# A change to a kernel

A Trainium2 kernel in Tile for eight cores. Each change is traced through the code before it is run; then its result is given, and at the end why.

## The inputs

From the reference program:

~~~python
D_MODEL = 1024
BATCH = 1
SEQ = 512
DEPTH = 1
HEAD_DIM = 64
NORM_EPS = 1e-6
RWKV_HEADS = 8
RWKV_WIDTH = RWKV_HEADS * HEAD_DIM
LORA_DECAY = 64
LORA_AAA = 64
LORA_GATE = 128
RWKV_COLS = 3 * RWKV_WIDTH + LORA_DECAY + LORA_AAA + LORA_GATE
RWKV_SPLITS = (RWKV_WIDTH, 2 * RWKV_WIDTH, 3 * RWKV_WIDTH,
               3 * RWKV_WIDTH + LORA_DECAY, 3 * RWKV_WIDTH + LORA_DECAY + LORA_AAA)
RWKV_GN_EPS = 64e-5
CONV_WIDTH = 512
CONV_K = 3
CONV_COLS = 3 * CONV_WIDTH
ATTN_GROUPS = ((128, 1), (512, 4), (2048, 16))
HEADS_PER_GROUP = 4
ATTN_HEADS = HEADS_PER_GROUP * len(ATTN_GROUPS)
ATTN_WIDTH = ATTN_HEADS * HEAD_DIM
ATTN_COLS = 3 * ATTN_WIDTH
ATTN_OUT_WIDTH = HEADS_PER_GROUP * HEAD_DIM
ALIBI_MAX_EXP = 8.0
N_BRANCH = 3
GATE_COLS = N_BRANCH * D_MODEL
IN_COLS = RWKV_COLS + CONV_COLS + ATTN_COLS + GATE_COLS
IN_SPLITS = (RWKV_COLS, RWKV_COLS + CONV_COLS, RWKV_COLS + CONV_COLS + ATTN_COLS)
D_FF = ((8 * D_MODEL + 767) // 768) * 256
~~~

The reference program's inputs, by name, type and shape, before any split over the cores:

~~~text
x: bfloat16 [1, 512, 1024]
norm_mix_pre: bfloat16 [1, 1024]
norm_mix_post: bfloat16 [1, 1024]
norm_ffn_pre: bfloat16 [1, 1024]
norm_ffn_post: bfloat16 [1, 1024]
w_in: bfloat16 [1, 1024, 8704]
rwkv_mu: bfloat16 [1, 1792]
rwkv_w0: bfloat16 [1, 512]
rwkv_w_up: bfloat16 [1, 64, 512]
rwkv_a0: bfloat16 [1, 512]
rwkv_a_up: bfloat16 [1, 64, 512]
rwkv_g_up: bfloat16 [1, 128, 512]
rwkv_k_k: bfloat16 [1, 512]
rwkv_k_a: bfloat16 [1, 512]
rwkv_r_k: bfloat16 [1, 8, 64]
rwkv_ln_w: bfloat16 [1, 512]
rwkv_ln_b: bfloat16 [1, 512]
conv_w: bfloat16 [1, 3, 512]
w_branch: bfloat16 [1, 1280, 1024]
w_out: bfloat16 [1, 1024, 1024]
w_ffn_in: bfloat16 [1, 1024, 5632]
w_ffn_out: bfloat16 [1, 2816, 1024]
~~~

## The kernel

This version passes the check below. Parts that the changes do not touch are left out, as marked.

~~~python
import math
import ml_dtypes
import numpy as np
import concourse.bass as bass
from concourse import mybir
from concourse.replica_groups import get_cc_xor_peer_info
BF = mybir.dt.bfloat16
F32 = mybir.dt.float32
ACT = mybir.ActivationFunctionType
OP = mybir.AluOpType
AX = mybir.AxisListType
GROUPS = [list(range(8))]
# ... lines 13 to 31 left out
def _tables():
    bf = ml_dtypes.bfloat16
    i = np.arange(128)
    r, c = i[:, None], i[None, :]
# ... lines 36 to 43 stand in the diff
    tri_e = (r < c).astype(np.float32) - mid
    sel = np.concatenate([1 - mid, mid], 1)
    same = (r % 32 == c % 32).astype(np.float32)
# ... lines 47 to 80 left out
    return cbf, cf, am.astype(bf), aug.astype(bf)
def kernel(tc, ins, outs):
# ... lines 83 to 85 left out
    d_cbf = nc.inline_tensor(t_cbf, "c_bf")
# ... lines 87 to 89 left out
    G, SP = nc.gpsimd, nc.sync
# ... lines 91 to 105 left out
    V, S, T = InOrder(nc.vector), InOrder(nc.scalar), InOrder(nc.tensor)
# ... lines 107 to 109 left out
    with (
        tc.sbuf_pool(name="sb", bufs=1) as sb,
        tc.psum_pool(name="ps", bufs=1) as ps,
    ):
        cur = [sb]
        def mk(shape, dt, name, **kw):
            return cur[0].tile(shape, dt, name=name, **kw)
        def mkp(shape, dt, name, **kw):
            return sb.tile(shape, dt, name=name, **kw)
# ... lines 119 to 139 stand in the diff
        w_lora = mk([128, 8, 256], BF, "w_lora")
        w_rkv = mk([128, 8, 3, 64], BF, "w_rkv")
        w2 = mk([128, 8, 192], BF, "w2")
        NQ = 2
# ... lines 144 to 150 stand in the diff
            (SP if n % 2 else nc.scalar).dma_start(out=gn[n * 8:(n + 1) * 8, :], in_=ins[nm][0].rearrange("(k p) -> k p", p=128))
        SP.dma_start(out=w_lora[:], in_=w_in[0, :, 1536:1792].rearrange("(k p) c -> p k c", p=128))
        pid = SP.partition_id()
# ... lines 154 to 158 left out
        SP.dma_start(out=mu_b[:], in_=ins["rwkv_mu"][:, 0:1536].rearrange("o (n c) -> o n c", n=3)[:, :, bass.ds(pid * 64, 64)]
                     .to_broadcast([128, 3, 64]))
        mu_c = mk([128, 2], BF, "mu_c")
        SP.dma_start(out=mu_c[:], in_=ins["rwkv_mu"][0, 1536:1792].rearrange("(n p) -> p n", n=2))
        ident, sut, sui = cbf[:, 0], cbf[:, 1], cbf[:, 2]
        w_za = mk([128, 128], BF, "w_za")
        G.memset(w_za[:], 0.0)
# ... lines 166 to 170 left out
        cf = mkp([128, 386], F32, "cf")
        SP.dma_start(out=cf[:], in_=d_cf[:, 0:386])
        prm = mk([128, 5, 64], BF, "prm")
        def param(n):
            nm = ["rwkv_k_k", "rwkv_k_a", "rwkv_r_k", "rwkv_ln_w", "rwkv_ln_b"][n]
            src = ins[nm][0] if nm == "rwkv_r_k" else ins[nm][:]
            return SP.dma_start(out=prm[:, n, :], in_=src.to_broadcast([128, 64]))
        param(0)
        param(1)
        mhalf = mkp([128, 4], F32, "mhalf")
        G.memset(mhalf[:], -0.5)
        ones_bf = mkp([128, 128], BF, "ones_bf")
        G.memset(ones_bf[:], 1.0)
        ones_f = mkp([128, 128], F32, "ones_f")
        G.memset(ones_f[:], 1.0)
        H = mk([128, 8, PAD + 512], BF, "H")
        G.memset(H[:, :, 0:PAD], 0.0)
        Z = mk([128, 2, PAD + 512], BF, "Z")
        G.memset(Z[:, :, 0:PAD], 0.0)
        junk = mk([64, 1024], BF, "junk")
        ss0 = mk([64, 2], F32, "ss0")
        S.activation(junk[:, 0:512], x_own[:, 0:512], ACT.Square, accum_out=ss0[:, 0:1])
        V.scalar_tensor_tensor(junk[:, 512:1024], x_own[:, 512:1024], 1.0, x_own[:, 512:1024], OP.mult, OP.mult, accum_out=ss0[:, 1:2])
        identf = mkp([64, 64], F32, "identf")
        V.tensor_copy(out=identf[:], in_=ident[0:64, 0:64])
        tp = bank("A", (128, 8, 64), BF)
        for k in range(8):
            tr(tp[:, k], x_own[:, k * 128:(k + 1) * 128], ident[0:64, 0:64])
# ... lines 199 to 211 left out
        V.tensor_copy(out=gcol[:], in_=gps[:])
# ... lines 213 to 227 left out
        zl = bank("A", (128, 2, 64))
# ... lines 229 to 232 left out
        S.copy(z_own[:], zl[:])
# ... lines 234 to 237 left out
        def warm(n):
            pw = bank("A")
            for _ in range(n):
                mm(pw[:, 0:128], lhsT=ones_bf[:], rhs=ones_bf[:], start=True, stop=True, skip_group_check=True)
        warm(48)
        gsq = mkp([128, 8, 3], BF, "gsq")
        V.tensor_copy(out=gsq[:, :, 0], in_=ones_bf[:, 0:8])
        gsf = mkp([128, 8], F32, "gsf")
        V.tensor_tensor(gsf[:], gcol[:, 8:16], gcol[:, 8:16], OP.mult)
        V.tensor_copy(out=gsq[:, :, 1], in_=gsf[:])
        V.tensor_tensor(gsq[:, :, 2], gsf[:], gsq[:, :, 1], OP.subtract)
        g12 = mkp([128, 8], F32, "g12")
        V.tensor_tensor(g12[:], gcol[:, 8:16], gcol[:, 16:24], OP.mult)
        xsq = mk([128, 8, 64], BF, "xsq")
        G.tensor_tensor(xsq[:], xT[:], xT[:], OP.mult)
        xg = mkp([128, 8, 64], F32, "xg")
        G.tensor_tensor(xg[:], xT[:], gb(2), OP.mult)
        xg1 = mkp([128, 8, 64], F32, "xg1")
        G.tensor_tensor(xg1[:], xT[:], gb(1), OP.mult)
        sA = mkp([TQ, NQ], F32, "sA")
        mu_f = mk([128, 2], F32, "mu_f")
        V.tensor_copy(out=mu_f[:], in_=mu_c[:])
        omu = mk([128, 2], F32, "omu")
        V.tensor_scalar(omu[:], mu_f[:], -1.0, 1.0, OP.mult, OP.add)
        wr_f = w_rkv[:].rearrange("p k n c -> p k (n c)")
        for q in range(2):
            ks = slice(q * 4, q * 4 + 4)
            V.tensor_tensor(w2[:, ks], wr_f[:, ks], mu_b[:].rearrange("p n c -> p (n c)").unsqueeze(1).to_broadcast([128, 4, 192]), OP.mult)
            V.tensor_tensor(wr_f[:, ks], wr_f[:, ks], w2[:, ks], OP.subtract)
        seen = mk([128, 1], BF, "seen")
        seen_i = V.tensor_copy(out=seen[:], in_=H[:, 0, PAD:PAD + 1])
        def late(out_, in_):
            d = SP.dma_start(out=out_, in_=in_)
# ... lines 271 to 277 stand in the diff
        w_att = mk([128, 8, 8, 64], BF, "w_att")
        for s, (sec, g) in enumerate([(0, 0), (0, 1), (0, 2), (1, 1), (1, 2), (2, 0), (2, 1), (2, 2)]):
            late(w_att[:, :, s, :], cols(hd * 64 + (OFF_ATT + sec * 768 + g * 256), 64))
# ... lines 281 to 285 left out
        late(w_gate[:, :, 1, :], cols(pid * 128 + (OFF_GATE + 1024), 128))
        w_conv = mk([128, 8, 2, 64], BF, "w_conv")
        for s, sec in enumerate([1, 0]):
            late(w_conv[:, :, s, :], cols(pid * 64 + (OFF_CONV + sec * 512), 64))
        amask = mk([128, 2, 768], BF, "amask")
        late(amask[:], d_am[bass.ds(jj * 2, 2)].rearrange("q p f -> p q f"))
        aug = mk([12, 1792], BF, "aug")
        late(aug[:], d_aug[bass.ds(pid, 1)].rearrange("o p f -> (o p) f"))
        cvw_b = mk([64, 3], BF, "cvw_b")
        SP.dma_start(out=cvw_b[:], in_=ins["conv_w"][0].rearrange("n c -> c n"))
        for n in (0, 2):
            late(w_gate[:, :, n, :], cols(pid * 128 + (OFF_GATE + n * 1024), 128))
        x_tok = mkp([128, NQ, 256], BF, "x_tok")
        for j in range(4):
            late(x_tok[j * TQ:(j + 1) * TQ], x[0, :, j * 256:(j + 1) * 256].rearrange("(q t) c -> t q c", q=NQ))
        same = mkp([128, 128], F32, "same")
        late(same[:], d_cf[:, 386:514])
        w_br = mkp([128, 10, 1024], BF, "w_br")
        late(w_br[:, 4:10], ins["w_branch"][0, 512:1280].rearrange("(k p) c -> p k c", p=128))
        late(w_br[:, 0:4], ins["w_branch"][0, 0:512].rearrange("(k p) c -> p k c", p=128))
        w_o = mkp([128, 8, 1024], BF, "w_o")
        late(w_o[:], ins["w_out"][0].rearrange("(k p) c -> p k c", p=128))
        def Hc(k, c, sh=0):
            return H[:, k, PAD - sh + c * 128:PAD - sh + (c + 1) * 128]
        def mb(m, n=2):
            return m.unsqueeze(1).to_broadcast([128, n, 128])
        def bc(ap, n=2):
            return ap.unsqueeze(1).to_broadcast([128, n, 64])
        def bc2(ap):
# ... lines 315 to 320 stand in the diff
        def hs_(k):
            return hsel[:, k].rearrange("p a b -> p (a b)")
        q1_ = mk([64, 3, 256], BF, "qT")
        k12 = mk([64, 2, 256], BF, "kT12")
        k0 = mk([64, 512], BF, "kT0")
        xcs = mk([64, 512], F32, "xcs")
        vat = mk([128, 8, 64], BF, "vat")
        yb_s = mk([64, 8, 64], BF, "yb_s")
# ... lines 329 to 331 left out
        gtr = [mkp([128, 8, 64], BF, f"gtr{n}") for n in range(3)]
        def a2a(dst, src, pat, name):
            with tc.collective(replica_groups=GROUPS, shared_outs=[dst[:]], sems=1, stream=name) as cc:
                (rv,) = cc.sems
                inc = cc.remote_dma_broadcast_einops(dst[:], src[:], remote_sem=rv, rearrange=pat)
                cc.wait_inc(rv, inc, acquire=[dst[:]])
        def g_x():
            px = bank("A")
            for k in range(8):
                mm(px[:], lhsT=w_xk[:, k].rearrange("p a b -> p (a b)"), rhs=H[:, k, PAD:], start=k == 0, stop=k == 7)
                yield 512
            yield None
            S.copy(k0[:], px[64:128])
            S.copy(xcs[:], px[0:64])
        def g_qk():
            pq = bank("A", (128, 2, 256))
            for n in range(2):
                for k in range(8):
                    mm(pq[:, n], lhsT=w_att[:, k, 2 * n:2 * n + 2].rearrange("p a b -> p (a b)"), rhs=hs_(k),
                       start=(n == 0 and k == 0), stop=(n == 1 and k == 7))
                    yield 256
            yield None
            S.activation(q1_[:, 0], pq[0:64, 0], ACT.Copy, scale=0.125)
            V.tensor_scalar(q1_[:, 1], pq[64:128, 0], 0.125, None, OP.mult)
            S.activation(q1_[:, 2], pq[0:64, 1], ACT.Copy, scale=0.125)
            S.copy(k12[:, 0], pq[64:128, 1])
            pk = bank("A", (64, 512))
            for k in range(8):
                mm(pk[:, 0:256], lhsT=w_att[:, k, 4], rhs=hs_(k), start=k == 0, stop=k == 7)
                yield 256
            yield None
            S.copy(k12[:, 1], pk[:, 0:256])
        def g_v():
            pv = bank("A", (128, 8, 64))
            for c in range(4):
                for k in range(8):
                    mm(pv[:, c], lhsT=Hc(k, c), rhs=w_att[:, k, 5], start=(c == 0 and k == 0), stop=False)
                    yield 64
            for pp in range(2):
                for k in range(8):
                    mm(pv[:, 4 + 2 * pp:6 + 2 * pp], lhsT=hsel[:, k, pp], rhs=w_att[:, k, 6:8], start=False, stop=(pp == 1 and k == 7))
                    yield 128
            yield None
            S.copy(vat[:], pv[:])
        pes, dgs, rls = [None, None], [None, None], [None, None]
        def g_score(pp):
            sl = slice(pp * 128, (pp + 1) * 128)
            sA = bank("C")
            sB = bank("C")
            for g in range(3):
                n = 512 if g == 0 else 128
                o = sA[:] if g == 0 else sB[:, 128 * g - 128:128 * g]
                kt = k0[:] if g == 0 else k12[:, g - 1, sl]
                ka = aug[:, 768:1280] if g == 0 else aug[:, 1024 + 256 * g + pp * 128:1024 + 256 * g + pp * 128 + 128]
                mo = 0 if g == 0 else 384 + 128 * g
                mm(o, lhsT=ident, rhs=amask[:, pp, mo:mo + n], start=g < 2, stop=False)
                mm(o, lhsT=aug[:, g * 256 + pp * 128:g * 256 + pp * 128 + 128], rhs=ka, start=False, stop=False)
                mm(o, lhsT=q1_[:, g, sl], rhs=kt, start=False, stop=g != 1)
                yield 3 * n
            yield None
            nm = mk([128, 3], F32, f"nm{pp}")
            V.tensor_reduce(nm[:, 0:1], sA[:], AX.X, OP.max, negate=True)
            V.tensor_reduce(nm[:, 1:2], sB[:, 0:256], AX.X, OP.max, negate=True)
            V.tensor_tensor(nm[:, 2:3], nm[:, 0:1], nm[:, 1:2], OP.min)
            pe = pes[pp] = mk([128, 768], BF, f"pe{pp}")
            l_ = mk([128, 2], F32, f"l{pp}")
            S.activation(pe[:, 0:512], sA[:], ACT.Exp, bias=nm[:, 2:3], accum_out=l_[:, 0:1])
            S.activation(pe[:, 512:768], sB[:, 0:256], ACT.Exp, bias=nm[:, 2:3], accum_out=l_[:, 1:2])
            rls[pp] = l_
        def g_div(pp):
            yield None
            rl = mk([128, 2], F32, f"rl{pp}")
            V.tensor_tensor(rl[:, 0:1], rls[pp][:, 0:1], rls[pp][:, 1:2], OP.add)
            V.reciprocal(rl[:, 1:2], rl[:, 0:1])
            dgs[pp] = mk([128, 128], BF, f"dg{pp}")
            V.tensor_scalar(dgs[pp][:], ident, rl[:, 1:2], None, OP.mult)
        yc_v = yc_s[:].rearrange("p s (w q) -> p s w q", q=2)
        ptss = [None, None]
        def g_pt(pp):
            pts = ptss[pp] = mk([128, 6, 128], BF, f"pts{pp}")
            for lo, hi in ((0, 4), (4, 6)):
                pt_ps = bank("A", (128, 4, 128))
                for n in range(lo, hi):
                    mm(pt_ps[:, n - lo], lhsT=pes[pp][:, n * 128:(n + 1) * 128], rhs=dgs[pp][:], start=n == lo, stop=n == hi - 1)
                if lo == 0:
                    S.copy(pts[:, lo:hi], pt_ps[:, 0:hi - lo])
                else:
                    V.tensor_copy(out=pts[:, lo:hi], in_=pt_ps[:, 0:hi - lo])
                yield 128 * (hi - lo)
        def g_py(pp):
            py = bank("A", (64, 128))
            for n in range(6):
                vi = n if n < 4 else 4 + 2 * pp + (n - 4)
                mm(py[:], lhsT=vat[:, vi], rhs=ptss[pp][:, n], start=n == 0, stop=n == 5)
            V.tensor_copy(out=yc_v[:, :, :, pp], in_=py[:].rearrange("p (s w) -> p s w", s=8))
            if pp == 1:
                a2a(yc_r, yc_s, "R p S t -> S p R t", "yc")
            yield 768
        def g_conv():
            cvw = mk([64, 3], F32, "cvw")
            V.tensor_copy(out=cvw[:], in_=cvw_b[:])
            u = mk([64, 514], F32, "u")
            G.memset(u[:, 0:2], 0.0)
            p1 = bank("A")
            for k in range(8):
                mm(p1[:], lhsT=w_conv[:, k].rearrange("p a b -> p (a b)"), rhs=H[:, k, PAD:], start=k == 0, stop=k == 7)
                yield 512
            yield None
            bsb = mk([64, 512], F32, "bsb")
# ... lines 441 to 453 stand in the diff
            pg = bank("A")
            for k in range(8):
                mm(pg[:], lhsT=w_gate[:, k, n], rhs=H[:, k, PAD:], start=k == 0, stop=k == 7)
                yield 512
            yield None
            tgt = mk([128, 512], F32, f"tgt{n}", tag="tgt", bufs=2)
            S.activation(tgt[:], pg[:], ACT.Tanh, scale=0.5)
            gts = mk([128, 8, 64], BF, f"gts{n}")
            G.tensor_scalar(gts[:], tgt[:].rearrange("p (s t) -> p s t", s=8), 0.5, 0.5, OP.mult, OP.add)
            a2a(gtr[n], gts, "R p S t -> S p R t", f"gate{n}")
        def g_sq():
            pA = bank("A", (TQ, NQ))
            for q in range(NQ):
                for k in range(8):
                    mm(pA[:, q:q + 1], lhsT=xsq[:, k, q * TQ:(q + 1) * TQ], rhs=gsq[:, k, 0:1],
                       start=q == 0 and k == 0, stop=q == NQ - 1 and k == 7)
            yield 256
            yield None
            V.tensor_copy(out=sA[:], in_=pA[:])
        def part(g, n):
            for _ in range(n):
                x_ = next(g, None)
                yield x_
        lmx = [mk([128, 512], F32, f"lmix{n}") for n in range(2)]
        def shift_mix(n, rows_, dst):
            V.scalar_tensor_tensor(dst, Z[rows_, n, PAD - 1:PAD + 511], mu_f[rows_, n:n + 1], lmx[n][rows_], OP.mult, OP.add)
# ... lines 480 to 496 stand in the diff
            gtm = bank("A", (128, 4, 64))
            for c in range(4):
                mm(gtm[:, c], lhsT=late_gate[0][:, c * 128:(c + 1) * 128], rhs=g_up[:], start=c == 0, stop=c == 3)
            yield 256
            yield None
            S.copy(gsb[:], gtm[:])
# ... lines 503 to 510 left out
        a_tm = mk([128, 4, 128], BF, "a_tm")
        bkr = mk([128, 3, 4, 64], BF, "bkr")
        v_tm = mk([128, 4, 64], BF, "v_tm")
        vsum = mk([128, 4], F32, "vsum")
        cm = mk([64, 4, 4, 128], BF, "cm")
        prs = [None, None]
        def g_rkv(c):
            hf, c2 = c // 2, c % 2
            if c2 == 0:
                prs[hf] = bank("B", (128, 2, 256))
            pr = prs[hf]
            for k in range(8):
                mm(pr[:, c2, 0:192], lhsT=Hc(k, c), rhs=wr_f[:, k], start=(c2 == 0 and k == 0), stop=False)
                yield 192
                mm(pr[:, c2, 0:192], lhsT=Hc(k, c, 1), rhs=w2[:, k], start=False, stop=(c2 == 1 and k == 7))
                yield 192
        def kk_norm(hf):
            h2s = slice(hf * 2, hf * 2 + 2)
            pr = prs[hf]
            V.tensor_tensor(kk0[:, h2s], pr[:, :, 64:128], bc(prm[:, 0]), OP.mult)
            S.activation(kksq[:, h2s], kk0[:, h2s], ACT.Square)
            V.tensor_reduce(kks[:, h2s], kksq[:, h2s], AX.X, OP.add)
            V.tensor_scalar(kksm[:, h2s], kks[:, h2s], 1e-12, None, OP.max)
            G.tensor_tensor(kinv[:, h2s], kksm[:, h2s], mhalf[:, 0:2], OP.pow)
        def kk_scale(hf):
            h2s = slice(hf * 2, hf * 2 + 2)
            S.copy(rkvs[:, h2s], prs[hf][:, :, 0:192])
            V.tensor_tensor(kkn[:, h2s], kk0[:, h2s], bc2(kinv[:, h2s]), OP.mult)
            V.scalar_tensor_tensor(a_tm[:, h2s, 0:64], kkn[:, h2s], -1.0, eie[:, 1, h2s], OP.mult, OP.mult)
            V.tensor_tensor(bkr[:, 0, h2s], kka[:, h2s], kkn[:, h2s], OP.mult)
        rk = [g_rkv(c) for c in range(4)]
        pending += rk
        S.activation(lmx[0][:], Z[:, 0, PAD:], ACT.Copy, scale=omu[:, 0:1])
        lwa = mk([128, 512], BF, "lwa")
        lx0 = mk([64, 512], F32, "lx0")
        shift_mix(0, slice(0, 64), lx0[:])
        S.activation(lwa[0:64], lx0[:], ACT.Tanh)
        shift_mix(0, slice(64, 128), lwa[64:128])
        owed[0] = 0
        fill(5000)
        za_ps = bank("A", (128, 4, 128))
        for c in range(4):
# ... lines 553 to 559 stand in the diff
        V.tensor_scalar(lw[:], tz[:, :, 0:64], 1.0, cdec, OP.add, OP.mult)
        need(rk[1])
        kk_norm(0)
        a_ = mk([128, 4, 64], F32, "a_")
        V.tensor_scalar(a_[:], tz[:, :, 64:128], 0.5, 0.5, OP.mult, OP.add)
        cum = bank("A", (128, 2, 4, 64))
# ... lines 566 to 570 left out
        S.activation(eni[:], cum[:, 0], ACT.Exp, scale=-1.0)
        kka = mk([128, 4, 64], F32, "kka")
        V.tensor_tensor(kka[:], a_[:], eni[:], OP.mult)
        kk_scale(0)
        need(rk[2])
# ... lines 576 to 582 stand in the diff
            pab = bank("A", (64, 2, 2, 128), BF)
            for c2 in range(2):
                tr(pab[:, 0, c2], a_tm[:, hf * 2 + c2, 0:64], ident)
                tr(pab[:, 1, c2], bkr[:, 0, hf * 2 + c2], ident)
            V.tensor_copy(out=cm[:, 0:2, h2s], in_=pab[:])
        def gram_l(hf):
            zcs[hf] = bank("C", (128, 2, 128))
            for c2 in range(2):
                c = hf * 2 + c2
                mm(zcs[hf][:, c2], lhsT=cm[:, 0, c], rhs=cm[:, 1, c], start=c2 == 0, stop=c2 == 1)
            plts[hf] = bank("A", (128, 2, 128))
            for c2 in range(2):
                c = hf * 2 + c2
                mm(plts[hf][:, c2], lhsT=cm[:, 1, c], rhs=cm[:, 0, c], start=c2 == 0, stop=c2 == 1)
        fill(1000)
        gram_t(0)
        need(rk[3])
        kk_norm(1)
        S.activation(eie[:, 0], cum[:, 0], ACT.Exp)
        kan = mk([128, 4, 64], F32, "kan")
        G.tensor_scalar(kan[:], a_[:], -1.0, None, OP.add)
        G.tensor_tensor(kan[:], kan[:], bc(prm[:, 1], 4), OP.mult)
        def g_kr():
            G.tensor_scalar(kan[:], kan[:], 1.0, None, OP.add)
            G.tensor_tensor(kp[:], kan[:], rkvs[:, :, 64:128], OP.mult)
            G.tensor_tensor(bkr[:, 1], kp[:], eni[:], OP.mult)
            G.tensor_tensor(bkr[:, 2], rkvs[:, :, 0:64], eie[:, 0], OP.mult)
            V.tensor_reduce(vsum[:], rkvs[:, :, 128:192], AX.X, OP.add)
            vmean = mk([128, 4], F32, "vmean")
            V.tensor_scalar(vmean[:], vsum[:], 1.0 / 64, None, OP.mult)
            G.tensor_tensor(v_tm[:], rkvs[:, :, 128:192], vmean[:].unsqueeze(2).to_broadcast([128, 4, 64]), OP.subtract)
            yield None
            pkr = bank("A", (64, 2, 4, 128), BF)
            for c in range(4):
                tr(pkr[:, 0, c], bkr[:, 1, c], ident)
                tr(pkr[:, 1, c], bkr[:, 2, c], ident)
                yield 256
            S.copy(cm[:, 2], pkr[:, 0])
            V.tensor_copy(out=cm[:, 3], in_=pkr[:, 1])
        mpq = mk([128, 3, 4, 128], BF, "mpq")
        def g_mpq():
            for n, (li, ri, msk) in enumerate([(2, 0, sut), (1, 3, sui), (2, 3, sui)]):
                pm = bank("A", (128, 4, 128))
                for c in range(4):
                    mm(pm[:, c], lhsT=cm[:, li, c], rhs=cm[:, ri, c], start=c == 0, stop=c == 3)
                    yield 128
                yield None
                V.tensor_tensor(mpq[:, n], pm[:], mb(msk, 4), OP.mult)
        def g_mv():
            pmv = bank("A", (128, 4, 64))
            for c in range(4):
                mm(pmv[:, c], lhsT=mpq[:, 0, c], rhs=v_tm[:, c], start=c == 0, stop=c == 3)
            yield 256
# ... lines 636 to 697 stand in the diff
        G.tensor_tensor(b2[:], b1[:], kp[:], OP.mult)
        bs = mk([128, 4], F32, "bs")
        V.tensor_reduce(bs[:], b2[:], AX.X, OP.add)
        b3 = mk([128, 4, 64], F32, "b3", tag="bb", bufs=2)
# ... lines 702 to 781 stand in the diff
            V.tensor_copy(out=yt[b * 64:(b + 1) * 64, 4:8], in_=yb_r[:, b::2])
            V.tensor_copy(out=yt[b * 64:(b + 1) * 64, 0:4], in_=ya_r[:, b::2])
        po = bank("B", (128, 8, 64))
        def branch(n, k0_, k1_):
            pbk = bank("A", (128, 8, 64))
# ... lines 787 to 796 left out
        mixed = [mkp([128, 8, 64], F32, f"mixed{n}") for n in range(2)]
        mix01 = mkp([128, 8, 64], BF, "mix01")
        mix2 = mkp([128, 8, 64], BF, "mix2")
# ... lines 800 to 803 left out
        pending.append(g_py(1))
        fill(1)
        V.tensor_tensor(mix01[:], mixed[0][:], mixed[1][:], OP.add)
        for b in range(2):
            for j in range(2):
                src = yc_r[:].rearrange("p (h b j) (w q) -> p h b j w q", b=2, j=2, q=2)
                dst = yt[b * 64:(b + 1) * 64, 8:10].rearrange("p h (w j q) -> p h w j q", j=2, q=2)
                V.tensor_copy(out=dst[:, :, :, j], in_=src[:, :, b, j])
# ... lines 812 to 818 left out
        p2_cm = tc.sbuf_pool(name="p2", bufs=1, reuse_waits="tile")
# ... lines 820 to 827 left out
        def colsum(dst, src, w):
# ... lines 829 to 900 left out
        V.tensor_copy(out=r1w[:], in_=pr1[:])
# ... lines 902 to 926 left out
        def ffn_out(q):
            fo = mk([128, 8, 8, TQ], BF, f"fo{q}")
            for mp in range(4):
# ... lines 930 to 935 left out
                dst = fo[:, :, mp * 2:mp * 2 + 2].rearrange("p s m t -> p m s t")
# ... lines 937 to 964 left out
        def finish(q):
# ... lines 966 to 968 left out
            with tc.collective(replica_groups=GROUPS, shared_outs=[XO[:]], sems=1, stream=f"xo{q}") as cc:
                (rv,) = cc.sems
                engines = [mybir.EngineType.Pool, mybir.EngineType.SP] + [mybir.EngineType.Activation] * q
                for arm in tc.SwitchCoreId(engines):
# ... lines 973 to 980 left out
                    if r == 0:
                        cc.wait_inc(rv, sum(bin(to_first(n).peer_dma_mask).count("1") for n in range(8)), acquire=[XO[:]])
                        for j in range(4):
                            dst = out[0, :, j * 256:(j + 1) * 256].rearrange("(r q t) c -> q t r c", r=8, q=NQ)[q]
# ... lines 985 to 997 left out
~~~

## The check

Each version is built for the chip and then run in the instruction-level simulator with its race detector on. The run must end, and the outputs must be finite and agree with the reference within bounds. A version can fail by a data race, a semaphore race, a deadlock, NaN or inf, wrong values, a read of memory that it has not written, or a refusal by the build. The simulator fills memory that was never written with NaN and refuses most reads of bytes that still belong to an earlier tile. Tile gives a tile its slot at its first write; tiles of one tag take their slots in the order in which the code first writes them, while other ready work may be reordered; a deadlock over slots is found when the kernel is built.

## Change 1, to the kernel above

~~~diff
--- before.py
+++ after.py
@@ -36,8 +36,8 @@
     mats = [r == c, r < c, r <= c]
     for lv in range(7):
         b = 1 << lv
-        mats.append((r // (2 * b) == c // (2 * b)) & (r % (2 * b) >= b) & (c % (2 * b) < b))
-    mats.append((r // 2 == c // 2) & (c % 2 >= 1) & (r % 2 < 1))
+        m = (r // (2 * b) == c // (2 * b)) & (r % (2 * b) >= b) & (c % (2 * b) < b)
+        mats.append(m.T if lv else m)
     cbf = np.stack(mats, 1).astype(np.float32).astype(bf)
     mid = (r <= 63).astype(np.float32)
     tri_i = (r <= c).astype(np.float32) - mid
@@ -119,21 +119,37 @@
         def bank(tag, shape=(128, 512), dt=F32, name="pt"):
             return ps.tile(list(shape), dt, name=name, tag=tag, bufs={"A": 4, "B": 2, "C": 2}[tag])
         mm, tr = T.matmul, T.transpose
-        pending, owed = [], [0]
-        def fill(n):
+        pending, extra, owed, held = [], [], [0], set()
+        def advance(lst):
+            try:
+                return next(lst[0])
+            except StopIteration:
+                lst.pop(0)
+                return 0
+        def fill(n, ev=1):
             owed[0] = min(owed[0], 0) + n
-            while owed[0] > 0 and pending:
-                try:
-                    n = next(pending[0])
-                except StopIteration:
-                    pending.pop(0)
-                    continue
+            fresh = set()
+            while owed[0] > 0:
+                for lst in (pending, extra):
+                    if lst and lst[0] not in fresh and (ev > 0 or lst[0] not in held):
+                        break
+                else:
+                    return
+                g = lst[0]
+                if g in held:
+                    held.discard(g)
+                    ev -= 1
+                n = advance(lst)
                 if n is None:
-                    break
-                owed[0] -= n
+                    held.add(g)
+                    fresh.add(g)
+                else:
+                    owed[0] -= n
         def need(g):
-            while g in pending:
-                fill(1 - owed[0])
+            for lst in (pending, extra):
+                while g in lst:
+                    held.discard(lst[0])
+                    advance(lst)
             owed[0] = 0
         p1_cm = tc.sbuf_pool(name="p1", bufs=1)
         cur[0] = p1_cm.__enter__()
@@ -144,7 +160,7 @@
         TQ = 64 // NQ
         x_own = mkp([64, 1024], BF, "x_own")
         SP.dma_start(out=x_own[:], in_=x[0])
-        cbf = mkp([128, 11, 128], BF, "cbf")
+        cbf = mkp([128, 10, 128], BF, "cbf")
         nc.scalar.dma_start(out=cbf[:, 0:4], in_=d_cbf[:, 0:4])
         gn = mkp([32, 128], BF, "gn")
         for n, nm in enumerate(["norm_mix_pre", "norm_mix_post", "norm_ffn_pre", "norm_ffn_post"]):
@@ -271,7 +287,7 @@
             tc.add_manual_dep(d.ins, seen_i.ins.name, SYNC, reason="behind the gather")
         def cols(off, n):
             return w_in[0, :, bass.ds(off, n)].rearrange("(k p) c -> p k c", p=128)
-        late(cbf[:, 4:11], d_cbf[:, 4:11])
+        late(cbf[:, 4:10], d_cbf[:, 4:10])
         w_xk = mk([128, 8, 2, 64], BF, "w_xk")
         late(w_xk[:, :, 0], cols(pid * 64 + (OFF_CONV + 1024), 64))
         late(w_xk[:, :, 1], cols(hd * 64 + (OFF_ATT + 768), 64))
@@ -315,6 +331,7 @@
             return ap.unsqueeze(2).to_broadcast([128, 2, 64])
         tts = [[mk([128, 2, 128], BF, f"tt{n}_{c}") for c in range(4)] for n in range(2)]
         lts = [mk([128, 2, 128], BF, f"lt{c}") for c in range(2)]
+        lms = [[mk([128, 2, 2, 128], BF, f"lm{n}_{c}") for c in range(2)] for n in range(3)]
         hsel = mk([128, 8, 2, 128], BF, "hsel")
         for pp in range(2):
             V.tensor_copy(out=hsel[:, :, pp], in_=H[:, :, bass.ds(jv + (PAD + pp), 128, step=4)])
@@ -441,13 +458,16 @@
             S.copy(bsb[:], p1[64:128])
             V.tensor_tensor(u[:, 2:514], p1[0:64], xcs[:], OP.mult)
             yield None
-            v1 = mk([64, 512], F32, "v1", tag="cv", bufs=2)
+            v1 = mk([64, 512], F32, "v1")
             S.activation(v1[:], u[:, 2:514], ACT.Copy, scale=cvw[:, 2:3])
-            v2 = mk([64, 512], F32, "v2", tag="cv", bufs=2)
-            V.scalar_tensor_tensor(v2[:], u[:, 1:513], cvw[:, 1:2], v1[:], OP.mult, OP.add)
-            v3 = mk([64, 512], F32, "v3", tag="cv", bufs=2)
-            V.scalar_tensor_tensor(v3[:], u[:, 0:512], cvw[:, 0:1], v2[:], OP.mult, OP.add)
-            G.tensor_tensor(yb_s[:], v3[:].rearrange("p (s t) -> p s t", s=8),
+            v2 = xcs
+            S.activation(v2[:], u[:, 1:513], ACT.Copy, scale=cvw[:, 1:2])
+            G.tensor_tensor(v1[:], v1[:], v2[:], OP.add)
+            yield None
+            v3 = v2
+            S.activation(v3[:], u[:, 0:512], ACT.Copy, scale=cvw[:, 0:1])
+            G.tensor_tensor(v1[:], v1[:], v3[:], OP.add)
+            G.tensor_tensor(yb_s[:], v1[:].rearrange("p (s t) -> p s t", s=8),
                             bsb[:].rearrange("p (s t) -> p s t", s=8), OP.mult)
             a2a(yb_r, yb_s, "R p S t -> S p R t", "yb")
         def g_gate(n):
@@ -480,17 +500,17 @@
         def g_lora():
             S.activation(lmx[1][:], Z[:, 1, PAD:], ACT.Copy, scale=omu[:, 1:2])
             yield None
-            lx = mk([128, 512], F32, "lx1")
+            lx = lmx[0]
             S.activation(lx[:], Z[:, 1, PAD - 1:PAD + 511], ACT.Copy, scale=mu_f[:, 1:2])
             G.tensor_tensor(lx[:], lx[:], lmx[1][:], OP.add)
-            yield None
-            yield None
-            yield None
+            for _ in range(2):
+                yield None
             sgl = mk([128, 512], BF, "sgl")
             S.activation(lmx[1][:], lx[:], ACT.Tanh, scale=0.5)
             G.tensor_scalar(sgl[:], lmx[1][:], 0.5, 0.5, OP.mult, OP.add)
             late_gate.append(sgl)
-            yield None
+            for _ in range(2):
+                yield None
         late_gate = []
         gsb = mk([128, 4, 64], F32, "gsb")
         def g_g():
@@ -553,7 +573,7 @@
             mm(za_ps[:, c], lhsT=ones_bf[0:1, :], rhs=za0[:], start=c == 0, stop=False)
         for c in range(4):
             mm(za_ps[:, c], lhsT=lwa[:, c * 128:(c + 1) * 128], rhs=w_za[:], start=False, stop=c == 3)
-        tz = mk([128, 4, 128], F32, "tz")
+        tz = mk([128, 4, 128], F32, "tz", tag="tgt", bufs=2)
         S.activation(tz[:], za_ps[:], ACT.Tanh, scale=0.5)
         lw = mk([128, 4, 64], F32R, "lw")
         cdec = -0.5 * math.exp(-0.5)
@@ -576,7 +596,7 @@
         zcs, plts = [None, None], [None, None]
         def z_mul(lv, hf):
             zs = mk([128, 2, 128], BF, f"zs{lv}_{hf}", tag=f"zs{hf}", bufs=2)
-            V.tensor_tensor(zs[:], zcs[hf][:], mb(cbf[:, 3 + lv]), OP.mult)
+            V.tensor_tensor(zs[:], zcs[hf][:], mb(cbf[:, 3]), OP.mult)
             return zs
         def gram_t(hf):
             h2s = slice(hf * 2, hf * 2 + 2)
@@ -636,62 +656,138 @@
             yield None
             S.copy(a_tm[:, :, 64:128], pmv[:])
         w_g, w_mv = g_g(), g_mv()
-        scores = [g_score(0), g_score(1)]
         gates = [g_gate(n) for n in range(3)]
-        conv = g_conv()
-        gx, kr, mpqs, lo1 = g_x(), g_kr(), g_mpq(), g_lora()
-        qk = g_qk()
-        pending += [part(gx, 6), part(kr, 1), part(gx, 2), part(qk, 8), part(kr, 4), gx, part(qk, 4), kr, part(qk, 5), part(mpqs, 5),
-                    part(qk, 4), part(mpqs, 5), lo1, part(qk, 4), part(w_mv, 1), qk, part(gates[1], 3), w_mv, part(mpqs, 5), part(gates[1], 5),
-                    mpqs, w_g, gates[1], part(conv, 4), g_v(), part(conv, 4), scores[0], g_sq(), conv, part(gates[0], 4), g_div(0),
-                    scores[1], part(gates[0], 4), g_pt(0), gates[0], part(gates[2], 4), g_div(1), g_py(0), part(gates[2], 4), g_pt(1), gates[2]]
+        kr, mpqs, lo1 = g_kr(), g_mpq(), g_lora()
+        pending += [kr, part(mpqs, 6), w_mv, mpqs, lo1, w_g]
+        extra += [g_x(), g_qk(), gates[1], g_conv(), g_v(), gates[0], g_sq(), gates[2]]
         owed[0] = 0
-        tps = [None] * 4
-        gram_l(0)
-        fill(1500)
+        tps = [None] * 2
         zz = [None] * 2
-        zz[0] = z_mul(0, 0)
-        V.tensor_tensor(lts[0][:], plts[0][:], mb(sut), OP.mult)
-        kk_scale(1)
-        fill(2048)
-        gram_t(1)
-        fill(1000)
-        gram_l(1)
-        zz[1] = z_mul(0, 1)
-        V.tensor_tensor(lts[1][:], plts[1][:], mb(sut), OP.mult)
-        fill(600)
-        for hf in range(2):
+        def levels(hf):
+            V.tensor_tensor(lms[0][hf][:], plts[hf][:].unsqueeze(1).to_broadcast([128, 2, 2, 128]),
+                            cbf[:, 4:6].unsqueeze(2).to_broadcast([128, 2, 2, 128]), OP.mult)
+            S.copy(lts[hf][:], plts[hf][:])
+            for n in range(1, 3):
+                G.tensor_tensor(lms[n][hf][:], lts[hf][:].unsqueeze(1).to_broadcast([128, 2, 2, 128]),
+                                cbf[:, 4 + 2 * n:6 + 2 * n].unsqueeze(2).to_broadcast([128, 2, 2, 128]), OP.mult)
+        def z_step(hf, lv):
+            zc = bank("C", (128, 2, 128))
+            for c2 in range(2):
+                tcur = tts[(lv + 1) % 2][hf * 2 + c2]
+                mm(zc[:, c2], lhsT=lms[(lv - 1) // 2][hf][:, (lv - 1) % 2, c2], rhs=tcur[:, 0], start=c2 == 0, stop=c2 == 1)
+            zz[hf] = mk([128, 2, 128], BF, f"zs{lv}_{hf}", tag=f"zs{hf}", bufs=2)
+            if hf == 0:
+                S.copy(zz[hf][:], zc[:])
+            else:
+                V.tensor_copy(out=zz[hf][:], in_=zc[:])
+        def u_step(hf, lv):
+            dst = tts[lv % 2]
+            for c2 in range(2):
+                told = tts[(lv + 1) % 2][hf * 2 + c2][:, 1] if lv else ident
+                if lv < 6:
+                    mm(tps[hf][:, c2, 0], lhsT=told, rhs=zz[hf][:, c2], start=False, stop=False, skip_group_check=True)
+                mm(tps[hf][:, c2, 1], lhsT=zz[hf][:, c2], rhs=told, start=False, stop=c2 == 1, skip_group_check=True)
+            lo = 0 if lv < 6 else 1
+            S.copy(dst[hf * 2][:, lo:2], tps[hf][:, 0, lo:2])
+            V.tensor_copy(out=dst[hf * 2 + 1][:, lo:2], in_=tps[hf][:, 1, lo:2])
+        def t_init(hf):
             tps[hf] = bank("B", (128, 2, 2, 128))
             mm(tps[hf][:].rearrange("p c n s -> p (c n) s"), lhsT=ident, rhs=ident.unsqueeze(1).to_broadcast([128, 4, 128]),
                start=True, stop=False, skip_group_check=True)
+        gram_l(0)
+        zz[0] = z_mul(0, 0)
+        levels(0)
+        fill(900, 0)
+        t_init(0)
+        kk_scale(1)
+        u_step(0, 0)
+        fill(3500)
+        z_step(0, 1)
+        fill(500)
+        gram_t(1)
+        u_step(0, 1)
+        fill(900, 0)
+        gram_l(1)
+        zz[1] = z_mul(0, 1)
+        levels(1)
+        t_init(1)
+        fsc = mk([64, 3], F32, "fsc")
         dps = bank("A", (64, 4, 2))
         for c in range(4):
             mm(dps[:, c], lhsT=lw[:, c].bitcast(F32), rhs=cf[:, 384:386], start=c == 0, stop=c == 3)
         dd = mk([64, 4, 2], F32, "dd")
         S.activation(dd[:], dps[:], ACT.Exp)
-        fsc = mk([64, 3], F32, "fsc")
         V.tensor_tensor(fsc[:], dd[:, 0:3, 0], dd[:, 1:4, 1], OP.mult)
-        for lv in range(7):
-            dst = tts[lv % 2]
-            for hf in range(2):
-                if lv:
-                    zcs[hf] = bank("C", (128, 2, 128))
-                    for c2 in range(2):
-                        tcur = tts[(lv + 1) % 2][hf * 2 + c2]
-                        mm(zcs[hf][:, c2], lhsT=lts[hf][:, c2], rhs=tcur[:, 0], start=c2 == 0, stop=c2 == 1)
-                    zz[hf] = z_mul(lv, hf)
-                    fill(512)
-            for hf in range(2):
-                for c2 in range(2):
-                    told = tts[(lv + 1) % 2][hf * 2 + c2][:, 1] if lv else ident
-                    if lv < 6:
-                        mm(tps[hf][:, c2, 0], lhsT=told, rhs=zz[hf][:, c2], start=False, stop=False, skip_group_check=True)
-                    mm(tps[hf][:, c2, 1], lhsT=zz[hf][:, c2], rhs=told, start=False, stop=c2 == 1, skip_group_check=True)
-                lo = 0 if lv < 6 else 1
-                S.copy(dst[hf * 2][:, lo:2], tps[hf][:, 0, lo:2])
-                V.tensor_copy(out=dst[hf * 2 + 1][:, lo:2], in_=tps[hf][:, 1, lo:2])
-                fill(512)
+        for i in range(5):
+            z_step(0, i + 2)
+            u_step(1, i)
+            fill(700, 1)
+            u_step(0, i + 2)
+            z_step(1, i + 1)
+            fill(700, 1)
         tfin = tts[0]
+        st = mk([64, 3, 64], BF, "st")
+        wu = mk([128, 4, 128], BF, "wu")
+        gt = mk([64, 2, 64], BF, "gt")
+        ft = mk([64, 3, 128], BF, "ft")
+        ysq = mk([128, 4, 64], F32, "ysq")
+        yvar = mk([128, 4], F32, "yvar")
+        yvt = mk([128, 4], F32, "yvt")
+        yl = mk([128, 4, 64], F32, "yl")
+        yrs = mk([128, 4], F32, "yrs")
+        yn = mk([128, 4, 64], F32, "yn")
+        ya_tm = mk([128, 4, 64], BF, "ya_tm")
+        ya_s = mk([64, 8, 64], BF, "ya_s")
+        bong = mk([128, 4, 64], F32, "bong")
+        lng = mk([128, 4, 64], F32, "lng")
+        ypss = [None] * 2
+        def solve(hf):
+            xps = bank("B", (128, 2, 128))
+            for c2 in range(2):
+                mm(xps[:, c2], lhsT=tfin[hf * 2 + c2][:, 1], rhs=a_tm[:, hf * 2 + c2], start=c2 == 0, stop=c2 == 1)
+            V.tensor_copy(out=wu[:, hf * 2:hf * 2 + 2], in_=xps[:])
+        def state(c):
+            hp = bank("B", (64, 64))
+            mm(hp[:], lhsT=bkr[:, 1, c], rhs=v_tm[:, c], start=True, stop=False)
+            mm(hp[:], lhsT=bkr[:, 0, c], rhs=wu[:, c, 64:128], start=False, stop=c == 0)
+            if c:
+                mm(hp[:], lhsT=gt[:, c - 1], rhs=st[:, c - 1], start=False, stop=True)
+            V.tensor_scalar(st[:, c], hp[:], fsc[:, c:c + 1], None, OP.mult)
+        def carry(cg, cfs):
+            g_ps = bank("A", (64, 64))
+            mm(g_ps[:], lhsT=ident[0:64, 0:64], rhs=ident[0:64, 0:64], start=True, stop=False)
+            mm(g_ps[:], lhsT=wu[:, cg, 0:64], rhs=bkr[:, 0, cg], start=False, stop=True)
+            S.copy(gt[:, cg - 1], g_ps[:])
+            f_ps = bank("A", (64, len(cfs), 128))
+            for n, c in enumerate(cfs):
+                mm(f_ps[:, n], lhsT=ident[0:64, 0:64], rhs=cm[:, 3, c], start=n == 0, stop=False)
+                mm(f_ps[:, n], lhsT=wu[:, c, 0:64], rhs=mpq[:, 1, c], start=False, stop=n == len(cfs) - 1)
+            S.copy(ft[:, cfs[0] - 1:cfs[-1]], f_ps[:])
+        def y_inner(hf):
+            yps = ypss[hf] = bank("A", (128, 2, 64))
+            for c2 in range(2):
+                mm(yps[:, c2], lhsT=mpq[:, 2, hf * 2 + c2], rhs=v_tm[:, hf * 2 + c2], start=c2 == 0, stop=False)
+            for c2 in range(2):
+                mm(yps[:, c2], lhsT=mpq[:, 1, hf * 2 + c2], rhs=wu[:, hf * 2 + c2, 64:128], start=False, stop=False)
+        def y_outer(c, stop):
+            mm(ypss[c // 2][:, c % 2], lhsT=ft[:, c - 1], rhs=st[:, c - 1], start=False, stop=stop)
+        def y_norm(hf):
+            h2s = slice(hf * 2, hf * 2 + 2)
+            S.activation(ysq[:, h2s], ypss[hf][:], ACT.Square)
+            V.tensor_reduce(yvar[:, h2s], ysq[:, h2s], AX.X, OP.add)
+            V.tensor_scalar(yvt[:, h2s], yvar[:, h2s], 1.0 / 64, 64e-5, OP.mult, OP.add)
+            V.tensor_tensor(yl[:, h2s], ypss[hf][:], lng[:, h2s], OP.mult)
+            G.tensor_tensor(yrs[:, h2s], yvt[:, h2s], mhalf[:, 0:2], OP.pow)
+        def y_out(hf):
+            h2s = slice(hf * 2, hf * 2 + 2)
+            V.tensor_tensor(yn[:, h2s], yl[:, h2s], bc2(yrs[:, h2s]), OP.mult)
+            V.tensor_tensor(ya_tm[:, h2s], yn[:, h2s], bong[:, h2s], OP.add)
+        def y_t(hf):
+            pya = bank("B", (64, 256), BF)
+            for c2 in range(2):
+                tr(pya[:, c2 * 128:(c2 + 1) * 128], ya_tm[:, hf * 2 + c2], ident)
+            V.tensor_copy(out=ya_s[:, hf * 4:hf * 4 + 4], in_=pya[:].rearrange("p (s t) -> p s t", s=4))
+        need(w_mv)
         b1 = mk([128, 4, 64], F32, "b1", tag="bb", bufs=2)
         G.tensor_tensor(b1[:], rkvs[:, :, 0:64], bc(prm[:, 2], 4), OP.mult)
         b2 = mk([128, 4, 64], F32, "b2", tag="bb", bufs=2)
@@ -702,80 +798,45 @@
         G.tensor_tensor(b3[:], rkvs[:, :, 128:192], bs[:].unsqueeze(2).to_broadcast([128, 4, 64]), OP.mult)
         b4 = mk([128, 4, 64], F32, "b4", tag="bb", bufs=2)
         G.tensor_tensor(b4[:], b3[:], bc(prm[:, 4], 4), OP.add)
-        need(w_mv)
-        wu = mk([128, 4, 128], BF, "wu")
-        for hf in range(2):
-            xps = bank("B", (128, 2, 128))
-            for c2 in range(2):
-                mm(xps[:, c2], lhsT=tfin[hf * 2 + c2][:, 1], rhs=a_tm[:, hf * 2 + c2], start=c2 == 0, stop=c2 == 1)
-            V.tensor_copy(out=wu[:, hf * 2:hf * 2 + 2], in_=xps[:])
-            fill(300)
-        st = mk([64, 3, 64], BF, "st")
-        g_ps = bank("A", (64, 2, 64))
-        def state(c):
-            hp = bank("B", (64, 64))
-            mm(hp[:], lhsT=bkr[:, 1, c], rhs=v_tm[:, c], start=True, stop=False)
-            mm(hp[:], lhsT=bkr[:, 0, c], rhs=wu[:, c, 64:128], start=False, stop=c == 0)
-            if c:
-                mm(hp[:], lhsT=gt[:, c - 1], rhs=st[:, c - 1], start=False, stop=True)
-            V.tensor_scalar(st[:, c], hp[:], fsc[:, c:c + 1], None, OP.mult)
+        solve(0)
+        u_step(1, 5)
+        fill(500, 0)
         state(0)
-        fill(256)
-        for c in range(1, 3):
-            mm(g_ps[:, c - 1], lhsT=ident[0:64, 0:64], rhs=ident[0:64, 0:64], start=c == 1, stop=False)
-        for c in range(1, 3):
-            mm(g_ps[:, c - 1], lhsT=wu[:, c, 0:64], rhs=bkr[:, 0, c], start=False, stop=c == 2)
-        gt = mk([64, 2, 64], BF, "gt")
-        S.copy(gt[:], g_ps[:])
-        fill(256)
+        z_step(1, 6)
+        pending += [g_score(0), g_div(0), g_score(1), g_pt(0), g_div(1), g_py(0), g_pt(1)]
         need(mpqs)
-        f_ps = bank("A", (64, 3, 128))
-        for c in range(3):
-            mm(f_ps[:, c], lhsT=ident[0:64, 0:64], rhs=cm[:, 3, c + 1], start=c == 0, stop=False)
-            mm(f_ps[:, c], lhsT=wu[:, c + 1, 0:64], rhs=mpq[:, 1, c + 1], start=False, stop=c == 2)
-        ft = mk([64, 3, 128], BF, "ft")
-        S.copy(ft[:], f_ps[:])
-        fill(256)
+        carry(1, [1])
+        y_inner(0)
+        fill(400, 0)
+        u_step(1, 6)
         state(1)
-        yps = bank("A", (128, 4, 64))
-        for c in range(4):
-            mm(yps[:, c], lhsT=mpq[:, 2, c], rhs=v_tm[:, c], start=c == 0, stop=False)
-        for c in range(4):
-            mm(yps[:, c], lhsT=mpq[:, 1, c], rhs=wu[:, c, 64:128], start=False, stop=False)
-        mm(yps[:, 1], lhsT=ft[:, 0], rhs=st[:, 0], start=False, stop=False)
-        fill(512)
+        y_outer(1, True)
+        need(w_g)
+        G.tensor_tensor(bong[:], b4[:], gsb[:], OP.mult)
+        G.tensor_tensor(lng[:], gsb[:], bc(prm[:, 3], 4), OP.mult)
+        fill(500)
+        solve(1)
+        fill(600)
+        carry(2, [2, 3])
+        y_inner(1)
+        fill(400, 0)
         state(2)
-        mm(yps[:, 2], lhsT=ft[:, 1], rhs=st[:, 1], start=False, stop=False)
-        fill(512)
-        mm(yps[:, 3], lhsT=ft[:, 2], rhs=st[:, 2], start=False, stop=True)
-        need(w_g)
-        bong = mk([128, 4, 64], F32, "bong")
-        G.tensor_tensor(bong[:], b4[:], gsb[:], OP.mult)
-        lng = mk([128, 4, 64], F32, "lng")
-        G.tensor_tensor(lng[:], gsb[:], bc(prm[:, 3], 4), OP.mult)
-        ysq = mk([128, 4, 64], F32, "ysq")
-        S.activation(ysq[:], yps[:], ACT.Square)
-        yvar = mk([128, 4], F32, "yvar")
-        V.tensor_reduce(yvar[:], ysq[:], AX.X, OP.add)
-        yvt = mk([128, 4], F32, "yvt")
-        V.tensor_scalar(yvt[:], yvar[:], 1.0 / 64, 64e-5, OP.mult, OP.add)
-        yl = mk([128, 4, 64], F32, "yl")
-        V.tensor_tensor(yl[:], yps[:], lng[:], OP.mult)
-        yrs = mk([128, 4], F32, "yrs")
-        G.tensor_tensor(yrs[:], yvt[:], mhalf[:], OP.pow)
-        yn = mk([128, 4, 64], F32, "yn")
-        V.tensor_tensor(yn[:], yl[:], yrs[:].unsqueeze(2).to_broadcast([128, 4, 64]), OP.mult)
-        ya_tm = mk([128, 4, 64], BF, "ya_tm")
-        V.tensor_tensor(ya_tm[:], yn[:], bong[:], OP.add)
-        fill(6000)
-        pya = bank("B", (64, 512), BF)
-        for c in range(4):
-            tr(pya[:, c * 128:(c + 1) * 128], ya_tm[:, c], ident)
-        ya_s = mk([64, 8, 64], BF, "ya_s")
-        V.tensor_copy(out=ya_s[:], in_=pya[:].rearrange("p (s t) -> p s t", s=8))
+        y_norm(0)
+        y_outer(2, False)
+        fill(500)
+        y_outer(3, True)
+        fill(800)
+        y_norm(1)
+        y_out(0)
+        fill(1500)
+        y_t(0)
+        fill(1500)
+        y_out(1)
+        fill(1500)
+        y_t(1)
         ya_r = mk([64, 8, 64], BF, "ya_r")
         a2a(ya_r, ya_s, "R p S t -> S p R t", "ya")
-        while pending:
+        while pending or extra:
             fill(10 ** 6)
         yt = mkp([128, 10, 64], BF, "yt")
         for b in range(2):
~~~

### Trace

1. Hunks in order.
 - `_tables`: mats 4 to 9 (levels 1 to 6) are transposed, the 11th mat goes, `cbf` shrinks to 10.
 - Scheduler: `fill(n, ev=1)` with two lists, `pending` and `extra`, plus `held` and `fresh`; `need` looks in both lists and drains the one that holds its generator, through that generator.
 - `late(cbf[:, 4:10])`.
 - New SBUF tiles `lms[3][2]`, 1024 bytes per partition each.
 - `g_conv`: `v1` is untagged, `v2`/`v3` alias `xcs`, and the multiply-adds become scalings on ScalarE and adds on GpSimd.
 - `g_lora`: `lx` aliases `lmx[0]`, and the yields change.
 - `tz` joins tag `tgt` (2 slots).
 - `z_mul` always uses `cbf[:, 3]`.
 - The generator list is split in two; `levels`, `z_step`, `u_step` and `t_init` are new; the two halves are staggered. PSUM tags B and C are used in a new order.
 - The tail becomes `solve`, `state`, `carry`, `y_*`, in halves.

2. Tables. Is the mask placement still right? The old form was `zs = (L T) * m_lv`. Now `lms` holds `plts` times m transposed, and as `lhsT` it gives (L * m) T. T is block diagonal with blocks of b = 2^lv, so in row r, column c the sum runs over k in c's block, where m(r,k) = m(r,c). The results are equal. Level 1 uses `lms[0][:, 0]` from `cbf[:, 4]`; level 3 uses `lms[1][:, 0]` from `cbf[:, 6]`; level 6 uses `lms[2][:, 1]` from `cbf[:, 9]`. The index 9 is the last of 10. The indices agree.

3. Operands of `levels`. The VectorE product takes one PSUM input (`plts`) and one SBUF input. GpSimd reads `lts` and `cbf`, both in SBUF, so it touches no PSUM. The Trainium skill's PSUM page forbids GpSimd there, and nothing here does so.

4. Stagger. Loop i=0: `z_step(0,2)` reads `tts[1]`, written by `u_step(0,1)`; `u_step(1,0)` uses `zz[1]` from `z_mul(0,1)`; `u_step(0,2)`; `z_step(1,1)` reads `tts[0][2..3]` from `u_step(1,0)`. Middle i=2: `z_step(0,4)`, `u_step(1,2)`, `u_step(0,4)`, `z_step(1,3)`. Last i=4: `z_step(0,6)`, `u_step(1,4)`, `u_step(0,6)`, `z_step(1,5)`; afterwards `u_step(1,5)`, `z_step(1,6)`, `u_step(1,6)`. Every T is written before its use.

5. Tag B, 2 slots: `prs[0]`, `prs[1]`, `tps[0]`, `tps[1]`, then `xps`, `hp`. `t_init(0)` needs `prs[0]` free, whose last reader is `kk_scale(0)`, already emitted. `t_init(1)` needs `prs[1]` free, read by `kk_scale(1)`, which is emitted before it. `solve(0)` comes after `u_step(0,6)`, which frees `tps[0]`. `state(0)` reuses the slot of `xps` after its copy. No cycle shows.

6. First fill after the lists are built. The emission order is
 `gram_l(0)`, `zz[0] = z_mul(0, 0)`, `levels(0)`, `fill(900, 0)`, `t_init(0)`, `kk_scale(1)`.
 `need(rk[3])` has popped everything up to `rk[3]`, so, as far as the printed lines show, the head of `pending` is `kr`. In `fill(900, 0)`: owed = 900, `fresh` is empty, `kr` is not in `held`, so the test `(ev > 0 or lst[0] not in held)` holds even with ev = 0. `advance` runs `g_kr` up to its first `yield None`.

7. What does that piece read? `G.tensor_tensor(kp[:], kan[:], rkvs[:, :, 64:128], OP.mult)` takes all four chunks. So do `bkr[:, 2]` from `rkvs[:, :, 0:64]`, `vsum` and `v_tm` from `rkvs[:, :, 128:192]`. Who writes `rkvs`? `S.copy(rkvs[:, h2s], prs[hf][:, :, 0:192])` in `kk_scale(hf)`. `kk_scale(0)` has written chunks 0 and 1. Chunks 2 and 3 are written by `kk_scale(1)`, which stands after this fill. Could the scheduler repair the order? The traced order defines which access is the read and which the later write, so the later copy becomes a write after a read, and the read gets the old bytes.

8. Did the old order differ? There the head was `part(gx, 6)`, six yields of 512; `fill(1500)` took three of them, and `kk_scale(1)` came before `kr` was reached. So the old code relied on that position and the new one breaks it. The declaration of `rkvs` is in left-out lines; no printed line fills chunks 2 and 3 earlier. The read therefore meets bytes that nothing wrote, which are NaN in the simulator.

9. The second list: is `g_qk` finished before `g_score(0)` reads `q1_`? By hand:
 - `fill(900,0)`: `kr` stops, x gives 2 yields, owed -124.
 - `fill(3500)`: `kr` ends, `mpqs` gives 512 and None, x gives 4, owed -208.
 - `fill(500)`: 128, then `w_mv` 256, owed -92.
 - `fill(900,0)`: `w_mv` stops, x gives its last 2.
 - Loop fills 1 to 9: the single event each time goes to `pending` first (`w_mv`, `mpqs` twice, five stops of `lo1`, `w_g`), so x stays held.
 - Loop fill 10: x resumes, `g_qk` gives 3 yields, owed -68.
 - `need(w_mv)` sets owed to 0; `fill(500,0)` gives 2 more. `g_qk` stands at 5 of 24 yields.
 Then `pending += [g_score(0), ...]`, and `fill(400, 0)` takes `g_score(0)` first, whose `mm(o, lhsT=q1_[:, g, sl], rhs=kt, ...)` reads `q1_` before `S.activation(q1_[:, 0], ...)` is emitted. `k0` has been written; `q1_` has not. This is a second read of the same kind, later.

10. Remaining places. `v2 = xcs`: its reader (`u`) is emitted earlier, so the overwrite follows it. `lx = lmx[0]`: both `shift_mix(0, ...)` reads come before `lo1`. `tz` in `tgt`: its last reader is `a_`, emitted before any gate, so the slot frees. `y_outer(1, True)` comes after `state(0)` and `carry(1, [1])`, which write `st[:, 0]` and `ft[:, 0]`. These close.

11. Weighing. The read in step 7 is certain on every schedule, since it is fixed by trace order, and it comes first: GpSimd and VectorE read `rkvs[:, 2:4]` before `kk_scale(1)` fills it. The premature `q1_` read follows. No earlier build refusal or slot cycle was found. The forecast is a read of never-written memory; the nearest alternative is the same fault reported as NaN.

Verdict before the run: it reads memory that it has not written, or goes out of bounds (chance of passing: 4 in 100).

### Result

The version read memory that it had not written, or went out of bounds.

~~~text
concourse.bass_interp.WorkerFailure: Worker process crashed during simulation: 1 (exit code 1), 2 (exit code 1), 3 (exit code 1), 4 (exit code 1), 5 (exit code 1), 6 (exit code 1), 7 (exit code 1), 8 (exit code 1)
Worker 1 raised RuntimeError: Attempt to read data for sbuf tensor rkvs_364 (id: 89) accessed memory that's partially uninitialized
(The other workers' errors are in this exception's `raised`, and on stderr.)
~~~

## Trying a fix

Step 7 found it: `rkvs_364` is partially uninitialized because only `kk_scale(0)` precedes `fill(900, 0)`. Step 9's `q1_` slip, and `g_py(0)` before `g_v`, need one list. Likewise `fill(3500)` runs `g_mpq` on `cm[:, 0, 2:4]` before `gram_t(1)` writes it. The patch reorders all these.

~~~diff
--- before.py
+++ after.py
@@ -698,12 +698,12 @@
         zz[0] = z_mul(0, 0)
         levels(0)
+        kk_scale(1)
         fill(900, 0)
         t_init(0)
-        kk_scale(1)
         u_step(0, 0)
+        gram_t(1)
         fill(3500)
         z_step(0, 1)
         fill(500)
-        gram_t(1)
         u_step(0, 1)
         fill(900, 0)
@@ -804,5 +804,5 @@
         state(0)
         z_step(1, 6)
-        pending += [g_score(0), g_div(0), g_score(1), g_pt(0), g_div(1), g_py(0), g_pt(1)]
+        extra += [g_score(0), g_div(0), g_score(1), g_pt(0), g_div(1), g_py(0), g_pt(1)]
         need(mpqs)
         carry(1, [1])
~~~

`kk_scale(1)` now fills `rkvs[:, 2:4]` before `kr`, `gram_t(1)` fills `cm` before `g_mpq`, and the scores follow `g_qk` and `g_v` in one list. No tile is added. Tag A should peak at its 4 slots, with `yps` of both halves and one open bank per list; tag C has no `z_step` left when scores open two. Left-out lines or a later race in the new tail remain the risk. Chance of passing: 77 in 100.

The patched version passed the check.

The pass confirms the three reorderings together, simulated only, not on a chip; no hunk was tested alone. The faults are cured. "need one list" is too strong: draining `extra` through `g_qk` and `g_v` first would also put those writes before the reads, whereas now the scores also wait behind `gates[2]`. The forecast's "one open bank per list" is false: `pending` is empty by then, and four A banks are open at `gram_l(1)`.

## Why change 1 failed

Tile takes dependences in traced order, so a read traced before its write gets the old bytes. In the first kernel `fill(1500)` took three yields of `part(gx, 6)`; `kk_scale(1)` followed, and `fill(2048)` reached `kr` only then. It stopped there, so `gram_t(1)` also came before `mpqs`. A chip would be harmed (not run): half of `rkvs` would be read stale.

The trace in hindsight. Steps 6 to 8 decided it and hold: the new `pending` head, zero `ev`, and `kk_scale(1)` after the fill. Step 9's count holds too: `g_qk` stands at 5 of 24 yields when the scores are queued. Its early `q1_` read was never reached in the failing version; in the patched version the scores follow `g_qk` in `extra`.

The trace passed over more reads of this kind. Step 9 names `q1_` only, yet `g_score(0)` reads `k12` too, which `g_qk` also writes. Step 9 counts `mpqs` at 512 in `fill(3500)`, yet does not ask who wrote `cm[:, 0, 2:4]`: `gram_t(1)` stood three lines later. And by the same count `g_py(0)` would read `vat` in the first round of the closing `while` loop, with `g_qk` at 16 of 24 and `g_v` not started.

Step 8's claim that no earlier line fills chunks 2 and 3, and step 6's `pending` head, leaned on left-out lines; the message bears out the first. Step 5's reuse of the freed `xps` slot rests on the slot pool, and the patched version passes with it.

To carry over. When a change reorders generator queues or rewrites their scheduler, take each generator piece by piece, find the earliest fill that can start it, and check that every part of a buffer that it reads was written by lines traced before that read, whether they stand in the main line or in another generator of either list; a zero event budget did not stop a generator that had never yielded.
